# A change to a kernel

A Trainium2 kernel in Tile. Each change is traced through the code before it is run; then its result is given, and at the end why.

## The inputs

From the reference program:

~~~python
D_MODEL = 1024
BATCH = 1
SEQ = 2048
DEPTH = 2
CONV_WIDTH = D_MODEL // 2
CONV_HEADS = 8
CONV_K = 3
POOL_WIDTH = D_MODEL // 2
POOL_WINDOWS = (2, 4, 8, 16)
POOL_GROUPS = len(POOL_WINDOWS)
POOL_GROUP_DIM = POOL_WIDTH // POOL_GROUPS
MIX_WIDTH = CONV_WIDTH + POOL_WIDTH
IN_COLS = 4 * CONV_WIDTH + 2 * POOL_WIDTH
NORM_EPS = 1e-6
kernel_name = "hybrid_shortconv_pool_parallel_adaln"
_drawn_inputs = setup_inputs
def setup_inputs(seed: int = 0) -> dict:
    key = jax.random.key(seed)
    ks = jax.random.split(key, 12)
    f32 = jnp.float32
    x = jax.random.normal(ks[0], (BATCH, SEQ, D_MODEL), f32)
    c = jax.random.normal(ks[1], (BATCH, D_MODEL), f32)
    w_ada = jax.random.normal(ks[2], (DEPTH, D_MODEL, 3 * D_MODEL), f32) * D_MODEL ** -0.5
    b_ada = 0.01 * jax.random.normal(ks[3], (DEPTH, 3 * D_MODEL), f32)
    g_pre = 1.0 + 0.02 * jax.random.normal(ks[4], (DEPTH, D_MODEL), f32)
    w_in = jax.random.normal(ks[5], (DEPTH, D_MODEL, IN_COLS), f32) * D_MODEL ** -0.5
    w_conv = jax.random.normal(ks[6], (DEPTH, CONV_K, CONV_WIDTH), f32) * CONV_K ** -0.5
    w_pool = jax.random.normal(ks[7], (DEPTH, POOL_GROUPS, POOL_GROUP_DIM, POOL_GROUP_DIM), f32) * POOL_GROUP_DIM ** -0.5
    pool_scale = 1.0 + 0.1 * jax.random.normal(ks[8], (DEPTH, POOL_WIDTH), f32)
    w_out = jax.random.normal(ks[9], (DEPTH, MIX_WIDTH, D_MODEL), f32) * MIX_WIDTH ** -0.5
    g_post = 1.0 + 0.02 * jax.random.normal(ks[10], (DEPTH, D_MODEL), f32)
    return {"x": x, "c": c, "w_ada": w_ada, "b_ada": b_ada, "g_pre": g_pre, "w_in": w_in,
            "w_conv": w_conv, "w_pool": w_pool, "pool_scale": pool_scale,
            "w_out": w_out, "g_post": g_post}
def setup_inputs(seed=0):
    import zlib
    import numpy as np
    out = dict(_drawn_inputs(seed))
    spreads = {}
    factors = {'b_ada': 2.823, 'g_post': 3.656}
    for name, (base, spread) in spreads.items():
        noise = np.random.default_rng([zlib.crc32(name.encode()), seed]).standard_normal(out[name].shape)
        drawn = base * np.exp(spread * noise) if base else spread * noise
        out[name] = __import__('jax').numpy.asarray(drawn.astype(out[name].dtype))
    for name, factor in factors.items():
        out[name] = (out[name] * factor).astype(out[name].dtype)
    return out
~~~

## The kernel

This version passes the check below. Parts that the changes do not touch are left out, as marked.

~~~python
from contextlib import ExitStack, contextmanager
import concourse.bass as bass
import concourse.tile as tile
from concourse import mybir
from concourse._compat import with_exitstack
F32 = mybir.dt.float32
F32R = mybir.dt.float32r
AF = mybir.ActivationFunctionType
ALU = mybir.AluOpType
P = 128
D = 1024
T = 2048
DEPTH = 2
KT = D // P
KH = KT // 2
HS = 512
# ... lines 17 to 19 left out
NCG = 4
# ... lines 21 to 26 left out
EXTRA = (2, 6)
@with_exitstack
def trunk(ctx: ExitStack, tc: tile.TileContext, xt, c, wada, vec, rcp, win, wupt, wpool, wout, out):
    nc = tc.nc
    const = ctx.enter_context(tc.tile_pool(name="const", bufs=1))
    slots = ctx.enter_context(tc.tile_pool(name="slots", bufs=1))
    held = {}
    @contextmanager
    def working(t, r, n, w, v):
        with ExitStack() as st:
            for name, bufs in (("t", t), ("r", r), ("l", n), ("w", w), ("v", v)):
                if bufs:
                    held[name] = st.enter_context(tc.tile_pool(name=name + str(t), bufs=bufs, reuse_waits="tile"))
# ... lines 40 to 45 left out
    def half(name, dtype=F32):
        return held["r"].tile([P, HS], dtype, tag="r", name=name)
    def landing(name, dtype=F32):
        return held["l"].tile([P, HS], dtype, tag="l", name=name)
    def slot(i, shape, name, dtype=F32R):
        return slots.tile(shape, dtype, tag=f"q{i}", name=name)
# ... lines 52 to 71 left out
    wu = {
        (l, g): dram.tile([P, KT, P], F32, name=f"wu{l}_{g}") for l in range(DEPTH) for g in range(NCG)
    }
    x1 = [dram.tile([P, KT, TB], F32, name=f"x1_{b}") for b in range(NB)]
    yin = {(l, b): dram.tile([P, KT, TB], F32, name=f"yin{l}_{b}") for l in range(DEPTH) for b in range(NB)}
    late = [dram.tile([P, KH, 3, HS], F32, name=f"late{n}") for n in range(DEPTH * NB)]
    sums = {
        (l, n): dram.tile([P, 2, 4, KH * P], F32R, name=f"sums{l}_{n}") for l in range(DEPTH) for n in range(3 * NCG)
    }
    ysp = {
        (l, b): dram.tile([P, KT, TB], F32, name=f"ysp{l}_{b}") for l in range(DEPTH) for b in range(NB)
# ... lines 83 to 85 left out
    E2, E1 = 0.7, 1.22
    class Work:
        def __init__(self):
# ... lines 89 to 113 stand in the diff
        else:
            e_hi.tensor_copy(hi, src)
        e_lo.tensor_tensor(lo, src, hi.bitcast(F32), op=ALU.subtract)
    class Weights:
# ... lines 118 to 138 stand in the diff
    def load_first(src, dst, raw, defer):
        raw = raw.rearrange("p (a b) -> p a b", b=P)
        nc.sync.dma_start(raw, src)
        parts = [
            lambda n=n: split(raw[:, n * KH : (n + 1) * KH], dst[n][:, 0], dst[n][:, 1], nc.scalar, nc.gpsimd)
            for n in range(2)
        ]
        parts[0]()
        defer.append(parts[1])
# ... lines 148 to 152 left out
    def ada_fin(l, kind, k0, k1):
# ... lines 154 to 156 left out
        nc.vector.tensor_tensor(mod[:, l, s], mod[:, l, s], vecs[:, l, V_ADA + s.start : V_ADA + s.stop], op=ALU.add)
        if kind == 1:
            nc.vector.scalar_tensor_tensor(
                apre[:, l, ks], mod[:, l, s], 1.0, vecs[:, l, V_PRE + k0 : V_PRE + k1], op0=ALU.add, op1=ALU.mult
            )
        elif kind == 2:
            nc.vector.tensor_tensor(gg[:, l, ks], mod[:, l, s], vecs[:, l, V_POST + k0 : V_POST + k1], op=ALU.mult)
    def ada_task(l, j):
        w = []
        def load():
            for n in range(2):
                w.append(landing("adaw"))
                nc.sync.dma_start(w[n], wada[l, j][:, n * HS : (n + 1) * HS])
        def steps():
            for n, m in enumerate((mod, mod2)):
                nc.vector.scalar_tensor_tensor(
# ... lines 173 to 184 stand in the diff
        nc.vector.scalar_tensor_tensor(r, a, 1.5, r, op0=ALU.add, op1=ALU.mult)
    def rsqrt_steps(ps, n, r):
        v = half("rs_v")[:, :n]
        a = half("rs_a")[:, :n]
        nc.scalar.activation(a, ps, AF.Ln, bias=epsc)
        nc.scalar.activation(v, ps, AF.Identity, bias=epsc)
# ... lines 191 to 193 left out
        yield 3 * E2
    def rsqrt_short(ps, n, r, between=None):
        for i, _ in enumerate(rsqrt_steps(ps, n, r)):
            if i == 0 and between is not None:
                between()
        return r
    def mean_split(acc):
        ah, al = half("ah", F32R), half("al", F32R)
        split(acc, ah, al, nc.scalar, nc.vector)
        return ah, al
    def mean_mm(parts):
        ps = aux("ps_stat")
        for i in range(2):
            nc.tensor.matmul(ps, lhsT=ones, rhs=parts[i], start=i == 0, stop=i == 1)
        return ps
    def add_square(accs, s, src):
        if s not in accs:
            accs[s] = half("acc")
            nc.scalar.activation(accs[s], src, AF.Square)
            return 0
        q = half("sq")
        nc.scalar.activation(q, src, AF.Square)
        nc.vector.tensor_tensor(accs[s], accs[s], q, op=ALU.add)
        return E2
# ... lines 218 to 227 left out
    xstat = {}
    ry = {}
    def x_stat_task(b, s, k, accs, later):
        t = []
        def load():
# ... lines 233 to 245 stand in the diff
        nc.scalar.activation(hi, u, AF.Identity, bias=mod[:, l, k : k + 1])
    def prenorm_lo(hi, lo, l, k, u):
        nc.vector.scalar_tensor_tensor(lo, u, mod[:, l, k : k + 1], hi.bitcast(F32), op0=ALU.add, op1=ALU.subtract)
    PASSES = ((0, 0), (0, 1), (1, 0))
    def mm_k(ws, ps, rhs, k, first, last, passes=PASSES, end=(1, 0)):
        for wi, ri in passes:
            for s in range(len(ps)):
                nc.tensor.matmul(
                    ps[s],
                    lhsT=ws[k // KH][:, wi, k % KH, :],
                    rhs=rhs(k, ri, s),
                    start=first and (wi, ri) == PASSES[0],
# ... lines 258 to 263 left out
    def mix_task(l, g, n, later):
        raw = []
        def load():
            raw.append(landing("wupt"))
            nc.sync.dma_start(raw[0].rearrange("p (a b) -> p a b", b=P), wupt[l, g][:, n * KH : (n + 1) * KH])
        def steps():
            ps = aux("ps_wu")
            for k in range(KH):
                o = slice(k * P, (k + 1) * P)
                nc.tensor.matmul(ps[:, o], lhsT=raw[0][:, o], rhs=wp[l][:, g, :], start=True, stop=True)
            def keep():
                t = half("wk")
                nc.scalar.copy(t, ps)
# ... lines 277 to 283 stand in the diff
    def w_src(l, kind, i, half=None):
        w = wu[l, i] if kind == "up" else win[l, COL[kind] + i]
        return w if half is None else w[:, half * KH : (half + 1) * KH]
    def sum_task(l, n, u):
        kind, i = PAIRS[n]
# ... lines 289 to 291 left out
        def load():
            for h in (0, 1):
                rs.append(pair(landing(f"raw{h}", F32R)))
                for row in (1, 0):
                    src = w_src(l, PAIR_OF[kind][row], i)[:, h * KH + 2 * u : h * KH + 2 * u + 2]
                    nc.sync.dma_start(rs[h][:, 1 - row].bitcast(F32).rearrange("p (a b) -> p a b", b=P), src)
        def steps():
            r0, r1 = [t.bitcast(F32) for t in rs]
            x, xh = pair(half("s13", F32R)), pair(half("s13h", F32R))
            xf = x.bitcast(F32)
            tt = nc.vector.tensor_tensor
            a21, a11, a22, a12 = r0[:, 0], r0[:, 1], r1[:, 0], r1[:, 1]
            tt(xf[:, 0], a21, a22, op=ALU.add)
# ... lines 305 to 314 stand in the diff
            dst = sums[l, n]
            nc.gpsimd.dma_start(dst[:, 0, 0:4:2, cols].bitcast(F32), xh.bitcast(F32))
            nc.gpsimd.dma_start(dst[:, 1, 0:4:2, cols].bitcast(F32), xf)
# ... lines 318 to 324 stand in the diff
    IN_ORDER = [(kind, i) for i in range(NCG) for kind in ("ua", "up", "ca", "gp", "ba", "ga")]
    def windows(l, b, g, u):
        nc.vector.tensor_copy(hu[l][:, g, :], u[:, TB : TB + HALO])
        cur, w = u, 1
        while w < WINDOWS[g]:
            nxt = tmp("win")
            lo = 2 * w - 1
            nc.vector.tensor_tensor(nxt[:, lo:], cur[:, lo:], cur[:, lo - w : HALO + TB - w], op=ALU.add)
# ... lines 333 to 335 left out
        if b == 0:
            e = half("edge")[:, :HALO]
            nc.vector.tensor_tensor(e, cur[:, HALO : 2 * HALO], rc[:, g, :], op=ALU.mult)
        nc.vector.scalar_tensor_tensor(pd, pd, 1.0 / w, u[:, HALO:], op0=ALU.mult, op1=ALU.subtract)
# ... lines 340 to 353 left out
    class Later:
        def __init__(self):
            self.now, self.q = 0, []
        def __call__(self, n, f):
            self.q.append((self.now + n, f))
# ... lines 359 to 364 left out
        def flush(self):
            while self.q:
                self.tick()
    def in_phase(l, b, hrhs, tasks, later, started, yplaces, wplaces):
        y = [[None] * NH for _ in range(KT)]
        us, usb, zt, ct = {}, {}, {}, {}
        halves = lambda o, n: range(o, o + n, HS)
# ... lines 372 to 378 stand in the diff
            nc.vector.tensor_copy(u[:, :HALO], hu[l][:, g, :])
            for h, ps in zip(halves(o, n), pss):
                nc.scalar.copy(u[:, HALO + h : HALO + h + HS], ps)
            yield 0.2
            us[g] = yield from windows(l, b, g, u)
        def use_gp(g, o, n, pss):
            m = us[g]
# ... lines 386 to 392 stand in the diff
        def use_ua(i, o, n, pss):
            if o == 0:
# ... lines 395 to 401 stand in the diff
                ct[i] = tmp("cv")
                nc.vector.tensor_copy(zt[i][:, :2], hz[l][:, i, :])
            z = zt[i]
            for h, ps in zip(halves(o, n), pss):
                nc.vector.tensor_tensor(z[:, 2 + h : 2 + h + HS], ps, usb[i][:, h : h + HS], op=ALU.mult)
                yield E2
            if o + n == TB:
                nc.vector.tensor_copy(hz[l][:, i, :], z[:, TB : TB + 2])
            yield from conv(l, i, ct[i][:, o : o + n], z, o, n)
        def use_ba(i, o, n, pss):
            for h, ps in zip(halves(o, n), pss):
                t = ct[i][:, h : h + HS]
                nc.vector.tensor_tensor(t, ps, t, op=ALU.mult)
                yield E2
        def use_ga(i, o, n, pss):
            t = ct[i][:, o : o + n]
# ... lines 418 to 424 stand in the diff
        use = {"up": use_up, "gp": use_gp, "ua": use_ua, "ca": use_ca, "ba": use_ba, "ga": use_ga}
        order = START_ORDER
        pss, wss = started
# ... lines 428 to 434 stand in the diff
            kind, i = order[n]
            for _ in use[kind](i, 0, HS, [pss[n]]):
                pass
        for part in (range(0, 3), range(3, first)):
            ps1 = {n: bank("ps_in") for n in part} if part[0] == 0 else {}
            for n, k in [(n, k) for k in range(KT) for n in part] if ps1 else [(n, k) for n in part for k in range(KT)]:
                if n not in ps1:
# ... lines 442 to 448 stand in the diff
                if part[0]:
                    later.tick()
                    work.run(0.6)
                if k == KT - 1:
                    kind, i = order[n]
                    work.q.append(use[kind](i, HS, HS, [ps1[n]]))
# ... lines 455 to 465 stand in the diff
            m = 2 * (n - first)
            for k in range(KT):
# ... lines 468 to 480 stand in the diff
        later.flush()
        return lambda k: y[k]
    PRODUCTS = (
        ("A11", "B11"), ("S2", "T2"), ("S3", "T3"), ("S1", "T1"), ("A12", "B21"), ("A22", "T4"), ("S4", "B22"),
    )
    EARLY = ("B11", "T2", "T3", "T1")
# ... lines 487 to 499 stand in the diff
                n, (a, _) = m // 7, PRODUCTS[m % 7]
                kind, i = PAIRS[n]
                if a in SUM:
                    ops[m] = slot(ring[m % len(ring)], [P, 2, KH, P], "ws")
                    nc.gpsimd.dma_start(ops[m].rearrange("p a b c -> p a (b c)"), sums[l, n][:, :, SUM[a]])
                else:
                    row, part = QUARTER[a]
                    raws[m] = held["w"].tile([P, HS], F32, tag="w", name="raw")
                    nc.sync.dma_start(
# ... lines 509 to 522 stand in the diff
        def put_y(k, t):
            if k == NCG - 1:
                kept[k] = t
# ... lines 526 to 529 left out
        mult, add = ALU.mult, ALU.add
        tt = nc.vector.tensor_tensor
        def after_a(i, z, second, v, d):
            tt(second[:, hi], v, second[:, hi], op=mult)
            nc.vector.tensor_copy(hz[l][:, i, :], z[:, TB : TB + 2])
            ct[i] = tmp("cv")[:, :TB]
            yield E2 + 0.1
            yield from conv(l, i, ct[i], z, 0, TB)
        def after_b(i, t, second, v):
            tt(t[:, hi], v, t[:, hi], op=mult)
            yield E2
            tt(t, t, second, op=mult)
            put_y(i, t)
            yield E1
        def after_p(i, u, second):
            pd = yield from windows(l, b, i, u)
# ... lines 546 to 553 stand in the diff
        for f in fills[:4]:
# ... lines 555 to 561 stand in the diff
                z = tmp("z")
                nc.vector.tensor_copy(z[:, :2], hz[l][:, i, :])
# ... lines 564 to 570 left out
            for p, (_, hn) in enumerate(PRODUCTS):
                m = 7 * n + p
                load(m + 1 + LOAD)
                ps = bank("ps_in") if p < 4 else (a, c, d)[p - 4]
                for k in range(KH):
                    for wi, ri in PASSES:
                        nc.tensor.matmul(
                            ps, lhsT=ops[m][:, wi, k, :], rhs=h[hn][k][:, ri, :],
                            start=p < 4 and k == 0 and (wi, ri) == (0, 0), stop=k == KH - 1 and (wi, ri) == (1, 0),
                            skip_group_check=p > 3,
                        )
                later.tick()
                free = 2.5
                if n == 0:
                    if p in (0, 1):
                        for f in fills[4 + 4 * p : 8 + 4 * p]:
                            f[1]()
                            free -= E2
                        for f in fills[8 + 4 * p : 12 + 4 * p]:
                            f[0]()
                    opening(p)
# ... lines 592 to 602 stand in the diff
                    c = ps
                    tt(second[:, hi], c, v, op=add)
                    free -= E2
                elif p == 3:
                    d = ps
                    tt(second[:, hi], d, second[:, hi], op=add)
                    free -= E2
                elif p == 4 and kind == "P":
                    nc.scalar.copy(u[:, HALO : HALO + HS], a)
                elif p == 5:
                    tt(second[:, lo], c, v, op=add)
                    free -= E2
                    if kind == "A":
                        tt(second[:, lo], a, second[:, lo], op=mult)
                        free -= E2
                    else:
                        nc.scalar.activation(second, second, AF.Silu)
                    if kind == "B":
                        mix.drain()
                        t = ct[i]
                        tt(t[:, lo], a, t[:, lo], op=mult)
                        free -= E2
                elif p == 6:
                    if kind == "P":
                        tt(u[:, HALO + HS :], d, v, op=add)
                        mix.q.append(after_p(i, u, second))
                    else:
                        tt(v, d, v, op=add)
# ... lines 631 to 638 stand in the diff
        return kept
    OUT_ORDER = [0, 4, 1, 5, 2, 6, 7, 3]
    def log_exp():
        nc.scalar.preload_act_table_set("natural_log_exp_and_others")
    def y_fills(l, b, yplaces):
        y = [[None] * NH for _ in range(KT)]
        raws = {}
        def load(k, s):
            raws[k, s] = landing("yraw")
            nc.sync.dma_start(raws[k, s], yin[l, b][:, k, s * HS : (s + 1) * HS])
        def settle(k, s, kept):
            t = y[k][s] = slot(yplaces[k][s], [P, 2, HS], "y")
            src = kept[k][:, s * HS : (s + 1) * HS] if k in kept else raws.pop((k, s))
            split(src, t[:, 0], t[:, 1], nc.scalar, nc.vector)
        return y, load, settle
    def out_phase(l, b, y, nl, nb, ws, hplaces, lplaces):
        log_exp()
        h = {name: [None] * KH for name in EARLY + LATE}
        hp = iter(hplaces)
        spill = late[l * NB + b]
        tt = nc.vector.tensor_tensor
        accs = {}
# ... lines 661 to 663 left out
        def settle(t, raw):
            split(raw, t[:, 0], t[:, 1], nc.scalar, nc.vector)
        def operands(k):
            xs = []
            def load():
                for kk in (k, k + KH):
                    xs.append(tmp("xin")[:, :TB])
                    nc.sync.dma_start(xs[-1], x_src(nl, kk, nb * TB, TB))
            def steps():
                a, c = xs
                sh = lambda kk: mod[:, nl, kk : kk + 1]
                for t, kk in ((c, k + KH), (a, k)):
                    nc.vector.scalar_tensor_tensor(t, t, apre[:, nl, kk : kk + 1], rn, op0=ALU.mult, op1=ALU.mult)
                    yield E1
                b11, t1, t3, t2 = [place(k, name, hp) for name in ("B11", "T1", "T3", "T2")]
                r1, r3, r2 = [half(n) for n in ("r1", "r3", "r2")]
                nc.scalar.activation(c, c, AF.Identity, bias=sh(k + KH))
# ... lines 681 to 739 stand in the diff
            def load():
                spare[name, k] = landing("late")
                nc.sync.dma_start(spare[name, k], spill[:, k, n])
            def fin():
                t = h[name][k] = slot(p, [P, 2, HS], "h")
                settle(t, spare.pop((name, k)))
            return load, fin
        fills = [fill(n, name, k) for n, name in enumerate(LATE) for k in range(KH)]
        st = {}
        def opening(p):
            if p == 0:
                for _ in evict(KT - 1, ps):
                    pass
            if p == 1:
                st["parts"] = [mean_split(accs.pop(s)) for s in range(NH)]
            if p == 3:
                st["mean"] = [mean_mm(parts) for parts in st["parts"]]
                for s in range(NH):
                    ry[l, b, s] = rsqrt_short(st["mean"][s], HS, half("ry"))
        return h, fills, opening
    def finish_tasks(l, b, later):
        accs = {}
        def task(s, k):
            e = []
            def load():
                e.extend([landing("fin"), landing("fin")])
                nc.sync.dma_start(e[0], ysp[l, b][:, k, s * HS : (s + 1) * HS])
# ... lines 767 to 774 stand in the diff
                nc.gpsimd.dma_start(x1[b][:, k, s * HS : (s + 1) * HS], e[1])
                first = s not in accs
# ... lines 777 to 790 stand in the diff
        log_exp()
        pending = []
        def finish(yg, nt, o, xs, r):
            for q in range(4):
# ... lines 795 to 797 left out
                nc.vector.tensor_tensor(t, t, g, op=ALU.add)
# ... lines 799 to 801 left out
        for part, (po, n) in enumerate(((0, HS), (HS, HS // 2), (HS + HS // 2, HS // 2))):
            o = n0 + po
            if part == 0:
                yg = [wide("yg", n) for _ in range(4)]
            else:
                yg = [half("yg").rearrange("p (a b) -> p a b", b=n) for _ in range(4)]
            acc = half("yacc")[:, :n]
            xs = []
            pst = aux("ps_stat")[:, :n]
# ... lines 811 to 816 stand in the diff
                        ws.settle(2 * j + i // KH + 3)
                    mm_k(
                        [ws.ws[2 * j], ws.ws[2 * j + 1]], [ps],
                        lambda k, ri, s: y[k][po // HS][:, ri, po % HS : po % HS + n], k, i == 0, i == KT - 1,
                    )
                    if part == 2 and j == KT - 1 and i == 5:
                        nc.tensor.matmul(pst, lhsT=onesf, rhs=acc, start=True, stop=False)
                if j == 0 and pending:
                    pending.pop()()
                if part == 0 and j == 3:
                    for q in range(4):
                        xs.append(slot(spare[q], [P, 2, n], "xl", F32) if q < 3 else wide("xl", n))
                        nc.sync.dma_start(xs[q], x_pair(l, q, o, n))
                if part == 2 and j == KT - 1:
                    sq = half("sq")[:, :n]
# ... lines 832 to 835 left out
                else:
                    sq = half("sq")[:, :n]
# ... lines 838 to 855 left out
    def start(l):
# ... lines 857 to 905 left out
        def load_group(n):
# ... lines 907 to 910 left out
            raw = slot((18, 19, 26, 27)[n - 2], [P, D], "raw", F32) if 2 <= n < 6 else tmp("raw")[:, :D]
# ... lines 912 to 950 left out
        for n in range(KT):
# ... lines 952 to 979 left out
            if n == KT - 2:
                parts = half("ah", F32R), half("al", F32R)
# ... lines 982 to 1002 left out
    def out_weights(l, places, raw=None):
        return Weights([wout[l, j][:, n * KH : (n + 1) * KH] for j in range(KT) for n in range(2)], places, raw)
    with working(9, 4, 4, 3, 0):
        with tc.manual_schedule(engines={E.DVE, E.PE, E.Activation}):
            hrhs, started = start(0)
        with tc.manual_schedule():
            later = Later()
            tasks = [mix_task(0, g, n, later) for g in range(1, NCG) for n in range(2)]
            tasks += [ada_task(0, 2 * KT + k) for k in range(KT)]
            tasks += [call_task(lambda: ada_fin(0, 2, 0, KT), 0.3)]
            tasks += [sum_task(0, n, u) for n, u in units]
            tasks += [call_task(lambda: load_wpool(1), 0.1)]
            tasks += [sum_task(1, n, u) for n, u in mine("AB")[: 2 * EXTRA[0]]]
            tasks += [mix_task(1, g, n, later) for g in range(NCG) for n in range(2)]
            accs = {}
            tasks += [x_stat_task(1, s, k, accs, later) for s in range(NH) for k in range(KT)]
            y0 = in_phase(0, 0, hrhs, tasks, later, started, yplaces, wplaces)
# ... lines 1020 to 1025 stand in the diff
            h, fills, opening = out_phase(*blocks[n - 1], y, l, b, ws, hplaces, lplaces)
            ring = wplaces[:2] + yorder[:4] + wplaces[2:3]
            hp = {}
            it = iter(hplaces)
            for k in range(KH):
                for name in ("B11", "T1", "T3", "T2"):
                    hp[name, k] = next(it)
            it = iter(lplaces)
            for name in LATE:
                for k in range(KH):
                    hp[name, k] = next(it)
            later = Later()
            tasks = finish_tasks(*blocks[n - 1], later)
# ... lines 1039 to 1044 left out
            if (l, b) == (1, 0):
                tasks = [sum_task(1, n_, u) for n_, u in sorted(rest)[2 * EXTRA[1] :]] + tasks
# ... lines 1047 to 1049 left out
            old = ring
            after = [old[(nu + m) % len(old)] for m in range(len(old))]
            places = [hp[name, k] for name in EARLY for k in range(KH)]
            late_places = [hp[name, k] for name in LATE for k in range(KH)]
            d = dict(zip(PLACED, places))
# ... lines 1055 to 1057 left out
            if last:
                ws = out_weights(l, after + late_places[:9], lambda: landing("raw"))
            else:
                ws = out_weights(l, after[:3])
            inner = [(k, m) for k, m in PLACED if k != NCG - 1]
            def close(p):
                def f(kept):
                    if p == 0:
                        for q in inner[:4]:
                            y_load(*q)
                        ws.load(2)
                        return 0
                    for q in inner[4 * p - 4 : 4 * p]:
                        y_settle(*q, kept)
                    for q in inner[4 * p : 4 * p + 4]:
                        y_load(*q)
                    return 2.8 + (ws.settle(p - 2) if p > 2 else 0)
                return f
            closing = {p: close(p) for p in range(5)}
            kept = in_seven(l, b, h, fills, opening, tasks, later, old, closing)
# ... lines 1078 to 1082 left out
            if last:
                out_last(l, b, y, ws, late_places[9:])
def kernel(**inputs):
# ... lines 1086 to 1114 left out
    args = [nc.dram_tensor(k, v.shape, F32, kind="ExternalInput").ap() for k, v in arrays.items()]
    args.append(nc.dram_tensor("yt", (D, T), F32, kind="ExternalOutput").ap())
# ... lines 1117 to 1120 left out
~~~

## The check

Each version is built for the chip and then run in the instruction-level simulator with its race detector on. The run must end, and the outputs must be finite and agree with the reference within bounds. A version can fail by a data race, a semaphore race, a deadlock, NaN or inf, wrong values, a read of memory that it has not written, or a refusal by the build. The simulator fills memory that was never written with NaN and refuses most reads of bytes that still belong to an earlier tile. Tile gives a tile its slot at its first write; tiles of one tag take their slots in the order in which the code first writes them, while other ready work may be reordered; a deadlock over slots is found when the kernel is built.

## Change 1, to the kernel above

~~~diff
--- before.py
+++ after.py
@@ -89,25 +89,54 @@
             self.q = []
         def run(self, us):
             while us > 0 and self.q:
-                c = next(self.q[0], None)
+                try:
+                    c = next(self.q[0])
+                except StopIteration:
+                    self.q.pop(0)
+                    continue
                 if c is None:
-                    self.q.pop(0)
-                else:
-                    us -= c
+                    break
+                us -= c
             return us
         def drain(self):
-            self.run(1e9)
-    def queue(tasks, lead):
-        tasks = list(tasks)
-        loaded = 0
-        for i, (_, steps) in enumerate(tasks):
-            while loaded < min(len(tasks), i + lead + 1):
-                tasks[loaded][0]()
-                loaded += 1
-            if i == 0:
-                yield 0.1
-                yield 0.1
-            yield from steps()
+            while self.q:
+                self.run(1e9)
+    class Paced:
+        def __init__(self, tasks, lead, turns):
+            self.tasks, self.lead, self.turns = list(tasks), lead, turns
+            self.left = sum(t[2] for t in self.tasks)
+            self.loaded = self.at = 0
+            self.gen = None
+            self.credit = 0.0
+            self.prime(0)
+        def prime(self, at):
+            while self.loaded < min(len(self.tasks), at + self.lead + 1):
+                self.tasks[self.loaded][0]()
+                self.loaded += 1
+        def run(self, free=1e9):
+            self.credit = min(self.credit + self.left / max(1, self.turns), 4.0)
+            self.turns -= 1
+            if self.turns <= 0:
+                self.credit = 1e9
+            while self.at < len(self.tasks) and self.credit > 0 and free > 0:
+                if self.gen is None:
+                    self.prime(self.at)
+                    self.gen = self.tasks[self.at][1]()
+                try:
+                    c = next(self.gen)
+                except StopIteration:
+                    self.gen = None
+                    self.at += 1
+                    continue
+                if c is None:
+                    break
+                self.credit -= c
+                self.left -= c
+                free -= c
+        def drain(self):
+            self.turns = 0
+            while self.at < len(self.tasks):
+                self.run()
     def split(src, hi, lo, e_hi, e_lo):
         if e_hi is nc.scalar:
             nc.scalar.copy(hi, src)
@@ -118,21 +147,27 @@
         def __init__(self, src, places, raw=None):
             self.src, self.places, self.raws, self.ws = src, places, {}, {}
             self.raw = raw or (lambda: held["w"].tile([P, HS], F32, tag="w", name="raw"))
-            self.loaded = self.settled = 0
+            self.loaded = self.highs = self.settled = 0
         def load(self, upto):
             while self.loaded < min(upto, len(self.src)):
                 m = self.loaded
                 self.raws[m] = self.raw()
                 nc.sync.dma_start(self.raws[m].rearrange("p (a b) -> p a b", b=P), self.src[m])
                 self.loaded += 1
+        def high(self, upto):
+            self.load(upto)
+            while self.highs < min(upto, len(self.src)):
+                m = self.highs
+                self.ws[m] = slot(self.places[m % len(self.places)], [P, 2, KH, P], "ws")
+                nc.scalar.copy(self.ws[m][:, 0], self.raws[m].rearrange("p (a b) -> p a b", b=P))
+                self.highs += 1
         def settle(self, upto):
             us = 0
-            self.load(upto)
+            self.high(upto)
             while self.settled < min(upto, len(self.src)):
                 m = self.settled
-                t = slot(self.places[m % len(self.places)], [P, 2, KH, P], "ws")
-                split(self.raws.pop(m).rearrange("p (a b) -> p a b", b=P), t[:, 0], t[:, 1], nc.scalar, nc.vector)
-                self.ws[m] = t
+                t, raw = self.ws[m], self.raws.pop(m).rearrange("p (a b) -> p a b", b=P)
+                nc.vector.tensor_tensor(t[:, 1], raw, t[:, 0].bitcast(F32), op=ALU.subtract)
                 self.settled += 1
                 us += E2
             return us
@@ -173,12 +208,12 @@
                     w[n], w[n], 1.0, cb[:, n * HS : (n + 1) * HS], op0=ALU.mult, op1=ALU.mult, accum_out=m[:, l, j : j + 1]
                 )
                 yield E2
-        return load, steps
+        return load, steps, 2 * E2
     def call_task(f, us):
         def steps():
             f()
             yield us
-        return lambda: None, steps
+        return (lambda: None), steps, us
     def newton(r, v, a):
         nc.vector.scalar_tensor_tensor(a, v, -0.5, r, op0=ALU.mult, op1=ALU.mult)
         nc.vector.tensor_tensor(a, a, r, op=ALU.mult)
@@ -233,13 +268,24 @@
             t.append(landing("xin"))
             nc.sync.dma_start(t[0], x_src(0, k, b * TB + s * HS, HS))
         def steps():
-            yield add_square(accs, s, t[0])
+            first = s not in accs
+            if first:
+                accs[s] = half("acc")
+            q = accs[s] if first else half("sq")
+            nc.scalar.activation(q, t[0], AF.Square)
+            yield None
+            if not first:
+                nc.vector.tensor_tensor(accs[s], accs[s], q, op=ALU.add)
+                yield E2
             if k == KT - 1:
                 yield from stat_steps(accs.pop(s), (0, b, s), later)
-        return load, steps
+        return load, steps, E2 * ((k > 0) + (k == KT - 1))
     def stat_steps(acc, key, later):
-        parts = mean_split(acc)
-        later(3, lambda: xstat.update({key: mean_mm(parts)}))
+        ah, al = half("ah", F32R), half("al", F32R)
+        nc.scalar.copy(ah, acc)
+        yield None
+        nc.vector.tensor_tensor(al, acc, ah.bitcast(F32), op=ALU.subtract)
+        later(3, lambda: xstat.update({key: mean_mm((ah, al))}))
         yield E2
     def prenorm_hi(hi, l, k, u, r):
         nc.vector.scalar_tensor_tensor(u, u, apre[:, l, k : k + 1], r, op0=ALU.mult, op1=ALU.mult)
@@ -277,7 +323,7 @@
                 nc.gpsimd.dma_start(wu[l, g][:, n * KH : (n + 1) * KH], t.rearrange("p (a b) -> p a b", b=P))
             later(1, keep)
             yield 0.3
-        return load, steps
+        return load, steps, 0.3
     PAIRS = [(kind, i) for i in range(NCG) for kind in ("P", "A", "B")]
     COL = {"ua": UA, "ba": BA, "ca": CA, "ga": GA, "up": UP, "gp": GP}
     PAIR_OF = {"A": ("ua", "ca"), "P": ("up", "gp"), "B": ("ba", "ga")}
@@ -305,10 +351,12 @@
             tt(xf[:, 1], a11, a21, op=ALU.subtract)
             tt(r0[:, 1], xf[:, 0], a11, op=ALU.subtract)
             tt(r1[:, 1], a12, r0[:, 1], op=ALU.subtract)
+            yield 4 * 0.4
+            yield None
             nc.scalar.copy(xh, xf)
             for t in rs:
                 nc.scalar.copy(t[:, 0], t.bitcast(F32)[:, 1])
-            yield 4 * 0.4
+            yield None
             tt(x, xf, xh.bitcast(F32), op=ALU.subtract)
             for t in rs:
                 tt(t[:, 1], t.bitcast(F32)[:, 1], t.bitcast(F32)[:, 0], op=ALU.subtract)
@@ -318,7 +366,7 @@
             for m in range(2):
                 nc.gpsimd.dma_start(dst[:, :, 1 + 2 * m, cols].bitcast(F32), rs[m].bitcast(F32))
             yield E2 + 0.8
-        return load, steps
+        return load, steps, E2 + 2.4
     START_ORDER = [("ua", 0), ("ua", 1)] + [(kind, i) for i in range(2) for kind in ("ca", "ba", "ga")]
     START_ORDER += [(kind, i) for i in range(2) for kind in ("up", "gp")]
     START_ORDER += [(kind, i) for i in range(2, NCG) for kind in ("ua", "up", "ca", "gp", "ba", "ga")]
@@ -372,7 +420,11 @@
         def put_y(k, t, o, n):
             for h in halves(o, n):
                 d = y[k][h // HS] = slot(yplaces[k][h // HS], [P, 2, HS], "y")
-                split(t[:, h - o : h - o + HS], d[:, 0], d[:, 1], nc.scalar, nc.vector)
+                nc.scalar.copy(d[:, 0], t[:, h - o : h - o + HS])
+            yield None
+            for h in halves(o, n):
+                d = y[k][h // HS]
+                nc.vector.tensor_tensor(d[:, 1], t[:, h - o : h - o + HS], d[:, 0].bitcast(F32), op=ALU.subtract)
                 yield E2
         def use_up(g, o, n, pss):
             u = tmp("u")
@@ -386,7 +438,7 @@
             sg = tmp("sgp")[:, :TB]
             for h, ps in zip(halves(o, n), pss):
                 nc.scalar.activation(sg[:, h : h + HS], ps, AF.Silu)
-            yield 0.1
+            yield None
             pool_gate(l, g, m, sg)
             yield E1
             yield from put_y(NCG + g, m, 0, TB)
@@ -395,7 +447,7 @@
                 usb[i] = tmp("ua")
             for h, ps in zip(halves(o, n), pss):
                 nc.scalar.copy(usb[i][:, h : h + HS], ps)
-            yield 0.1
+            yield None
         def use_ca(i, o, n, pss):
             if o == 0:
                 zt[i] = tmp("z")
@@ -418,7 +470,7 @@
             sg = tmp("sga")[:, :n]
             for h, ps in zip(halves(o, n), pss):
                 nc.scalar.activation(sg[:, h - o : h - o + HS], ps, AF.Silu)
-            yield 0.1
+            yield None
             nc.vector.tensor_tensor(t, t, sg, op=ALU.mult)
             yield E1 * n / TB
             yield from put_y(i, t, o, n)
@@ -428,7 +480,7 @@
         first = len(wss)
         work = Work()
         mixes = [mix_task(l, 0, n, later) for n in range(2)]
-        for load, _ in mixes:
+        for load, _, _ in mixes:
             load()
         ws = Weights([w_src(l, *order[n], h) for n in range(first, len(order)) for h in range(2)], wplaces)
         for n in range(first):
@@ -442,7 +494,7 @@
                     ps1[n] = bank("ps_in")
                     work.run(5)
                 if n == 4 and k == 0:
-                    for _, steps in mixes:
+                    for _, steps, _ in mixes:
                         for _ in steps():
                             pass
                 mm_k(wss[n], [ps1[n]], lambda k, ri, s_: hrhs(k, ri, 1), k, k == 0, k == KT - 1)
@@ -455,11 +507,15 @@
                 if n == 4 and k == KT - 1:
                     ws.load(2)
                 if n == 5 and k == KT - 1:
-                    ws.settle(1)
-        work.drain()
-        ws.settle(2)
-        bg = Work()
-        bg.q.append(queue(tasks, 1))
+                    ws.high(1)
+                    ws.load(3)
+                if n == 6:
+                    if k == 3:
+                        ws.settle(1)
+                        ws.high(2)
+                    if k == KT - 1:
+                        ws.settle(2)
+        bg = Paced(tasks, 1, 7 * (len(order) - first) - 4)
         for n in range(first, len(order)):
             kind, i = order[n]
             ps = [bank("ps_in") for _ in range(NH)]
@@ -468,13 +524,15 @@
                 mm_k([ws.ws[m], ws.ws[m + 1]], ps, hrhs, k, k == 0, k == KT - 1)
                 later.tick()
                 free = 1.25
-                if k == 0:
-                    ws.load(m + 4)
-                if k in (3, 5):
-                    free -= ws.settle(m + 3 + k // 5)
+                hh = m + k // KH
+                if k % KH == 0:
+                    ws.high(hh + 3)
+                    ws.load(hh + 5)
+                if k % KH == 1:
+                    free -= ws.settle(hh + 3)
                 free = work.run(free)
-                if k != 7:
-                    bg.run(free)
+                if free > 0:
+                    bg.run(free + 1)
             work.q.append(use[kind](i, 0, TB, ps))
         work.drain()
         bg.drain()
@@ -487,13 +545,13 @@
     LATE = ("B21", "T4", "B22")
     QUARTER = {"A11": (0, 0), "A12": (0, 1), "A22": (1, 1)}
     SUM = {"S1": 0, "S2": 1, "S3": 2, "S4": 3}
-    LOAD, SETTLE = 6, 3
+    LOAD, HIGH, SETTLE = 6, 2, 1
     def in_seven(l, b, h, fills, opening, tasks, later, ring, closing):
         ops, raws = {}, {}
         kept = {}
         ct = {}
         nm = 7 * len(PAIRS)
-        pos = {"load": 0, "settle": 0}
+        pos = {"load": 0, "high": 0, "settle": 0}
         def load(upto):
             while pos["load"] < min(upto, nm):
                 m = pos["load"]
@@ -509,14 +567,22 @@
                         raws[m].rearrange("p (a b) -> p a b", b=P), w_src(l, PAIR_OF[kind][row], i, part)
                     )
                 pos["load"] += 1
+        def high(upto):
+            load(upto)
+            while pos["high"] < min(upto, nm):
+                m = pos["high"]
+                if m in raws:
+                    ops[m] = slot(ring[m % len(ring)], [P, 2, KH, P], "ws")
+                    nc.scalar.copy(ops[m][:, 0], raws[m].rearrange("p (a b) -> p a b", b=P))
+                pos["high"] += 1
         def settle(upto):
             us = 0
-            load(upto)
+            high(upto)
             while pos["settle"] < min(upto, nm):
                 m = pos["settle"]
                 if m in raws:
-                    ops[m] = slot(ring[m % len(ring)], [P, 2, KH, P], "ws")
-                    split(raws.pop(m).rearrange("p (a b) -> p a b", b=P), ops[m][:, 0], ops[m][:, 1], nc.scalar, nc.vector)
+                    raw = raws.pop(m).rearrange("p (a b) -> p a b", b=P)
+                    nc.vector.tensor_tensor(ops[m][:, 1], raw, ops[m][:, 0].bitcast(F32), op=ALU.subtract)
                     us += E2
                 pos["settle"] += 1
             return us
@@ -546,8 +612,9 @@
             pool_gate(l, i, pd, second)
             put_y(NCG + i, pd)
             yield E1
-        mix, bg = Work(), Work()
+        mix = Work()
         load(LOAD)
+        high(HIGH)
         settle(SETTLE)
         for f in fills[:4]:
             f[0]()
@@ -555,7 +622,7 @@
             f[1]()
         for f in fills[4:8]:
             f[0]()
-        bg.q.append(queue(tasks, 2))
+        bg = Paced(tasks, 2, nm - 4 - 9)
         for n, (kind, i) in enumerate(PAIRS):
             final = n == len(PAIRS) - 1
             if kind == "A":
@@ -592,11 +659,12 @@
                 if final and p in closing:
                     free -= closing[p](kept)
                 free -= settle(m + 1 + SETTLE)
+                high(m + 1 + HIGH)
                 if p == 0:
                     a = ps
-                elif p == 1:
                     v = held["v"].tile([P, HS], F32, tag="v", name="v")
                     nc.scalar.copy(v, a)
+                elif p == 1:
                     tt(v, ps, v, op=add)
                     free -= E2
                 elif p == 2:
@@ -631,8 +699,8 @@
                         mix.q.append(after_a(i, z, second, v, d) if kind == "A" else after_b(i, t, second, v))
                     free -= E2
                 free = mix.run(free)
-                if free > 0 and (n or p > 3) and n < len(PAIRS) - 1:
-                    bg.run(free)
+                if (n or p > 3) and n < len(PAIRS) - 1:
+                    bg.run(max(free, 0.1))
         mix.drain()
         bg.drain()
         later.flush()
@@ -681,59 +749,72 @@
                 nc.scalar.activation(b11[:, 0], a[:, :HS], AF.Identity, bias=sh(k))
                 tt(r1, a[:, HS:], a[:, :HS], op=ALU.subtract)
                 yield E2
+                yield None
                 nc.scalar.copy(t1[:, 0], r1)
                 tt(r2, c[:, HS:], r1, op=ALU.subtract)
                 yield E2
-                nc.scalar.copy(t2[:, 0], r2)
                 nc.vector.scalar_tensor_tensor(r3, c[:, HS:], sh(k), a[:, HS:], op0=ALU.subtract, op1=ALU.subtract)
                 yield E2
+                yield None
+                nc.scalar.copy(t2[:, 0], r2)
                 nc.scalar.copy(t3[:, 0], r3)
                 nc.vector.scalar_tensor_tensor(
                     b11[:, 1], a[:, :HS], sh(k), b11[:, 0].bitcast(F32), op0=ALU.add, op1=ALU.subtract
                 )
+                yield E2
+                tt(t1[:, 1], r1, t1[:, 0].bitcast(F32), op=ALU.subtract)
                 yield E2
                 tt(a[:, :HS], c[:, :HS], r2, op=ALU.subtract)
                 yield E2
                 nc.gpsimd.dma_start(spill[:, k, 0], c[:, :HS])
                 nc.gpsimd.dma_start(spill[:, k, 1], a[:, :HS])
                 nc.gpsimd.dma_start(spill[:, k, 2], c[:, HS:])
-                for t, raw in ((t1, r1), (t2, r2), (t3, r3)):
+                for t, raw in ((t2, r2), (t3, r3)):
                     tt(t[:, 1], raw, t[:, 0].bitcast(F32), op=ALU.subtract)
                     yield E2
-            return load, steps
+            return load, steps, 0
         def evict(j, ps):
-            us = 0
             for s in range(NH):
                 t = half("yg")
                 nc.scalar.activation(t, ps[s], AF.Copy, scale=gg[:, l, j : j + 1])
                 nc.gpsimd.dma_start(ysp[l, b][:, j, s * HS : (s + 1) * HS], t)
-                us += add_square(accs, s, ps[s])
-                yield us
+                first = s not in accs
+                if first:
+                    accs[s] = half("acc")
+                q = accs[s] if first else half("sq")
+                nc.scalar.activation(q, ps[s], AF.Square)
+                yield None
+                if not first:
+                    tt(accs[s], accs[s], q, op=ALU.add)
+                    yield E2
         def norm():
             for s in range(NH):
                 yield from rsqrt_steps(xstat.pop((nl, nb, s)), HS, rn[:, s * HS : (s + 1) * HS])
         rn = tmp("rn")[:, :TB]
-        work, bg = Work(), Work()
+        work = Work()
         work.q.append(norm())
-        bg.q.append(queue([operands(k) for k in range(KH)], 1))
+        ops = [operands(k) for k in range(KH)]
+        ops[0][0]()
+        nl_ = 0
         for j in range(KT):
             ps = [bank("ps_out") for _ in range(NH)]
             for n, k in enumerate(range(KT) if j else OUT_ORDER):
-                if n % KH == 0 and j:
-                    ws.load(2 * j + n // KH + 3)
+                hh = 2 * j + n // KH
                 mm_k([ws.ws[2 * j], ws.ws[2 * j + 1]], ps, lambda k, ri, s: y[k][s][:, ri], k, n == 0, n == KT - 1)
                 free = 1.25
+                if n % KH == 0:
+                    ws.high(hh + 3)
+                    ws.load(hh + 5)
                 if n % KH == 1:
-                    free -= ws.settle(2 * j + n // KH + 3)
-                free = work.run(free)
-                if free > 0 and (j or n > 5):
-                    bg.run(free)
-                if n % KH == 0 and not j:
-                    ws.load(2 * j + n // KH + 4)
+                    free -= ws.settle(hh + 3)
+                if n == 6 and j < KH:
+                    work.q.append(ops[j][1]())
+                    if j + 1 < KH:
+                        ops[j + 1][0]()
+                work.run(free)
             if j < KT - 1:
-                work.q.append(evict(j, ps))
+                work.q.insert(0, evict(j, ps))
         work.drain()
-        bg.drain()
         spare = {}
         def fill(n, name, k, it=iter(lplaces)):
             p = next(it)
@@ -767,8 +848,9 @@
                 nc.sync.dma_start(e[1], x_src(l, k, b * TB + s * HS, HS))
             def steps():
                 nc.vector.tensor_tensor(e[0], e[0], ry[l, b, s], op=ALU.mult)
+                yield E2
                 nc.vector.tensor_tensor(e[1], e[1], e[0], op=ALU.add)
-                yield 2 * E2
+                yield E2
                 if l + 1 == DEPTH:
                     nc.gpsimd.dma_start(out_dst(k, b * TB + s * HS, HS), e[1])
                     return
@@ -777,14 +859,15 @@
                 if first:
                     accs[s] = half("xacc")
                 q = accs[s] if first else e[0]
+                yield None
                 nc.scalar.activation(q, e[1], AF.Square)
-                yield 0.1
+                yield None
                 if not first:
                     nc.vector.tensor_tensor(accs[s], accs[s], q, op=ALU.add)
                     yield E2
                 if k == KT - 1:
                     yield from stat_steps(accs.pop(s), (l + 1, b, s), later)
-            return load, steps
+            return load, steps, E2 * (2 + (l + 1 < DEPTH) * ((k > 0) + (k == KT - 1)))
         return [task(s, k) for s in range(NH) for k in range(KT)]
     def out_last(l, b, y, ws, spare):
         n0 = b * TB
@@ -811,6 +894,7 @@
             for j in range(KT):
                 if part == 0 and j:
                     ws.load(2 * j + 6)
+                    ws.high(2 * j + 3)
                 ps = bank("ps_out")[:, :n]
                 for i, k in enumerate(OUT_ORDER if part or j == 0 else range(KT)):
                     if part == 0 and i % KH == 1:
@@ -1020,6 +1104,7 @@
             y = [y0(k) for k in range(KT)]
     with working(5, 8, 6, 3, 2), tc.manual_schedule():
         ws = out_weights(0, wplaces)
+        ws.load(3)
         ws.settle(2)
         for n, (l, b) in enumerate(blocks[1:], 1):
             lplaces = yorder[4:]
~~~

### Trace

1. Hunks in order.
 - `Work.run` treats `None` as a pause. `queue` is replaced by `Paced`, which calls `prime(0)` in its constructor.
 - `Weights` gains `high`, the ACT half of a split. Tags touched are `w`, or `l` where `raw` is `landing("raw")`, and the `q{i}` slots.
 - Tasks return a third item, a cost. `x_stat_task`, `stat_steps`, `sum_task`, `put_y`, `use_gp` and `use_ga` pause between ACT and DVE steps, and `use_ua` after its ACT copies (tags `r`, `t`, `l` and the `q{i}` slots).
 - `in_phase` changes its weight lead and builds `Paced(tasks, 1, ...)` (tag `l`).
 - `in_seven` gets `HIGH, SETTLE = 2, 1`, moves `v` to p=0, and builds `Paced(tasks, 2, nm - 4 - 9)` before its loop (tags `w`, `l`, `v`).
 - `out_phase` reorders operands, starts them at `n == 6`, and puts evictions at the queue's front (tags `t`, `r`). Finish tasks pause more.
 - `out_last` adds a `high`, and one `ws.load(3)` is added before the first `ws.settle(2)`.

2. `Work.drain` and pauses. Could a `None` strand a generator? `while self.q: self.run(1e9)` re-enters until the queue is empty, and `Paced.drain` sets `turns = 0`, so credit is 1e9 on every trip. Both terminate.

3. `Weights` in `in_phase`, tag `w`, 3 buffers. Before the loop, 2 are settled and 3 loaded. At hh=0, `ws.high(3)` and `ws.load(5)` leave raws 2, 3, 4 alive: three. `settle(3)` at k=1 frees raw 2, and at hh=1 `load(6)` holds 3, 4, 5. A middle trip has the same count, and the last is capped by `len(self.src)`. For slots in a ring of 3, `high(m + 3)` after k=0 writes index m+2, whose place was last used by m-1, already multiplied. After k=4, index m+3 takes m's place, when k<4 is finished. This closes.

4. `out_phase` weights. At j=0 the order is `OUT_ORDER`, where n=7 uses k=3, hence ws[0]. `high(4)` at n=4 writes index 3, the place of ws[0] in `after[:3]`. Is that a cycle? The ACT copy waits for PE's n=7 matmul. That matmul needs only y, ws[0], ws[1] and PSUM written by instructions emitted earlier, so PE arrives without the blocked copy. No cycle.

5. `operands`, tag `t`, 5 buffers: rn and two pairs of `xin`. At j=1, n=6, `ops[2][0]()` asks for a third pair while ops[0] still has its spills to emit. By the yields, ops[0] has passed its `a` subtract at n=5, and `work.run` at the same n=6 emits the spill DMAs. At j=2 the release comes at n=7. Between those points nothing on ACT or DVE needs a later SP load (`ws.high` runs at n=0 and 4), so the SP queue waits and then moves. This closes.

6. Tag `r`, 4 buffers, in `in_phase`. `x_stat_task` now holds `sq` across a pause. After `stat_steps` on trip i, ah and al live until the tick of trip i+3; acc appears at i+1 and sq at i+2. That is 4 at the end of i+2, and `later.tick()` at i+3 emits `mean_mm` before `work.run` can emit `edge`. An `edge` on i+1 or i+2 sees at most ah, al, acc. It fits exactly.

7. `in_seven` weights. `high(m + 1 + HIGH)` comes after `settle(m + 1 + SETTLE)`. At m=0, 7 are loaded, 2 settled, 3 high, and only A11, A12, A22 and their like use tag `w`, three of seven products. Positions mod 7 are 0, 4, 5; a window of settled-to-loaded (six wide at most) holds no more than three. `v` at p=0 reads `a`, set on the preceding line; its two-deep tag rotates per pair. Fine.

8. `Paced` inside `in_seven`. When are the first task loads emitted, and do they have landing room? The printed order is:
 - `for f in fills[4:8]: f[0]()` — four `landing("late")` tiles;
 - `bg = Paced(tasks, 2, nm - 4 - 9)` — its constructor runs `self.prime(0)`, whose loop goes to `min(len(self.tasks), 0 + 2 + 1)` = 3 tasks.

 A finish task's load does `e.extend([landing("fin"), landing("fin")])`; a sum task's takes `raw0` and `raw1`. Three tasks therefore request 6 landings. The earlier version put a lazy generator in `bg.q`, first advanced under `(n or p > 3)`, hence at n=0, p=4, after all fills were settled.

9. Count against tag `l`. `working(5, 8, 6, 3, 2)` gives `l` 6 buffers. First writes in code order on the SP queue:
 - fills 4–7: four slots;
 - tasks 0–2: six tiles, of which two take the free slots and four wait for fills 4–7;
 - at n=0, p=0: `f[1]()` of `fills[4:8]` settles those four, so the waiting four task tiles get slots. All 6 are now held by tasks 0–2;
 - still at p=0: `f[0]()` of `fills[8:12]` requests four more landings. None is free.

10. Who frees one? Only the steps of task 0, 1 or 2, which read their landings. They are emitted by `bg.run(max(free, 0.1))`, guarded by `(n or p > 3)`, so not before p=4. In front of them, at p=1, stand `f[1]()` of `fills[8:12]`: `settle(t, spare.pop((name, k)))`, a `split` with a copy on `nc.scalar` and a subtract on `nc.vector`, each reading one of the four unloaded landings.

11. The circle: SP's load of fill 8 waits for a task landing; its release needs task 0's vector operations (`tensor_tensor(e[0], e[0], ry...)`, or the sum task's adds), which sit behind fill 8's vector subtract; that subtract waits for fill 8's load. The Trainium skill's PSUM page states that the VectorE and ScalarE queues are strict FIFO, so nothing slips past. The code runs under `tc.manual_schedule()`, so the vector stream keeps code order too. Could PE or another engine release it? Task 0's tiles have no reader emitted earlier, so no.

12. Could the left-out lines after `tasks = finish_tasks(...)` change the count? They may extend the list. Escape would need the first three tasks to hold at most five landings in every block; the printed kinds at the front, finish and sum, each hold two. For block (1, 0) any prefix printed is sum tasks. The `in_phase` use is harmless: lead 1 with 4 landings, and the two mix landings ahead of it are already consumed at n=4.

13. Forecast. The weight leads, the `xin` wait and the `r` count close. The early priming in `in_seven` fills all six landings with tasks that run only after the fills waiting for those landings. That cycle does not depend on timing and precedes any output, so a deadlock over slots is expected, found at build.

Verdict before the run: it deadlocks (chance of passing: 6 in 100).

### Result

The version deadlocked.

~~~text
DeadlockException: Deadlock detected!
Tile late_3759 (needed by I-3760, InstDMACopy from kernel.py::823) is waiting for a slot of tag 'l' of pool 'l5' (bufs=6); all of that tag's slots are held by fin_3717, fin_3718, fin_3721, fin_3722, fin_3725, fin_3726.
If the tiles on a line above must be live at the same time, raise bufs= for their tag or give some of them another tag.
  line 1202, in kernel: with tile.TileContext(nc) as tc:
~~~

## Trying a fix

Steps 8 to 11 found it: late_3759 is the first load of fills[8:12], and the six fin tiles of tag 'l' in pool 'l5' (bufs=6) are the three tasks primed by the constructor's self.prime(0). Priming must wait until the fills are settled; run already primes.

~~~diff
--- before.py
+++ after.py
@@ -109,5 +109,4 @@
             self.gen = None
             self.credit = 0.0
-            self.prime(0)
         def prime(self, at):
             while self.loaded < min(len(self.tasks), at + self.lead + 1):
~~~

The first bg.run in in_seven stands at n=0, p=4, after fills[8:12] are settled at p=1, so three tasks then find six free landings. In in_phase priming moves to the first run, where two tasks fit in four. The remaining risk is the tail: y_load takes four landings in the final pair, so the paced tasks must be finished within 73 runs although each None ends one. The two runs beyond the 71 turns should suffice. Chance of passing: 79 in 100.

The patched version deadlocked.

~~~text
DeadlockException: Deadlock detected!
Tile yraw_5520 (needed by I-5521, InstDMACopy from kernel.py::715) is waiting for a slot of tag 'l' of pool 'l5' (bufs=6); all of that tag's slots are held by raw0_5387, raw0_5398, raw0_5492, raw1_5390, raw1_5401, raw1_5495.
If the tiles on a line above must be live at the same time, raise bufs= for their tag or give some of them another tag.
  line 1201, in kernel: with tile.TileContext(nc) as tc:
~~~

### A second try, on top of the first

The first fault is gone: late_3759 is no longer named, and a shortage it hid now shows. The message puts yraw_5520 behind raw0/raw1 of three sum tasks, six of six slots. Each None ends a bg.run, costs exhaust free, and no bg.run stands in the last pair; closing's y_load precedes bg.drain. The slip was set off by the pauses and pacing, so the drain must precede closing. The same place holds another: at m=77 raws 81 and 82 hold two of three 'w' slots. Where ws uses 'w', ws.load(2) needs two more; raw 81 is now settled only at p=3, since SETTLE is 1, but y_settle at p=2 needs SP loads behind the second. Loading one there suffices; ws.settle(2) loads the other at p=4.

~~~diff
--- before.py
+++ after.py
@@ -657,4 +657,5 @@
                     opening(p)
                 if final and p in closing:
+                    bg.drain()
                     free -= closing[p](kept)
                 free -= settle(m + 1 + SETTLE)
@@ -1150,5 +1151,5 @@
                         for q in inner[:4]:
                             y_load(*q)
-                        ws.load(2)
+                        ws.load(1)
                         return 0
                     for q in inner[4 * p - 4 : 4 * p]:
~~~

Draining at p=0 of the final pair emits the readers of every task landing before y_load asks for four, and later drains find nothing left. One ws raw brings tag 'w' to exactly three; the second comes after raw 81 is settled. The new risk is a burst of task steps without later.tick, but stats hold few of eight 'r' slots. Left-out lines around the task list and the end of the loop remain the main doubt. Chance of passing: 74 in 100.

The patched version passed the check.

The pass confirms that the two patches suffice together in the simulator; the patched version was not run on a chip. They cure the waits, but `ws.load(1)` was never tested alone. That pauses and spent `free` left three tasks holding the six landings rests on a partly left-out task list. Given up are the early priming, also in `in_phase`, and the lead of the second weight load, which now comes at p=4 of closing instead of p=0; leftover tasks are all emitted before closing. A `bg.prime(0)` at p=2 could restore some of the lead.

## Why change 1 failed

The deciding rule, from the messages and the code, is that a slot frees only after its tile's readers. Where an instruction ahead of those readers in the manually scheduled order of their engine needs a load, that load cannot wait for that slot. Before the change the lazy `queue` generator, first advanced at p=4, protected the fills.

The second deadlock obeys the same rule at the other end of `in_seven`: a prefetched task keeps its landings until its steps are emitted, so a drain after `closing` comes too late for `y_load`. Pacing spreads the steps but does not promise that they finish before the last pair.

The count of tag `w` follows it too. `SETTLE` was 3 before the change, so `settle(m + 1 + SETTLE)` at m=78 settled raw 81 at p=1, ahead of the `y_settle` calls of p=2. This third wait is read from the code; no message shows it.

On a chip. The build stops while the instructions are being ordered, so no program exists and nothing reaches a chip.

The trace in hindsight. The verdict before the run was right, by the right cause: steps 8 to 11 decided it.

One sentence of step 5 is false: "At j=2 the release comes at n=7". On that step's own start, with `norm()` already finished, j=2 reaches only the subtract into `t1` at n=7. The subtract into `a` follows at j=3, n=3, and the spills are emitted at n=4. The step's no-cycle finding survives, because `ws.load(hh + 5)` leads `ws.high(hh + 3)` by two.

Step 6's timing is not established either. `bg.run(free + 1)` still has time left after the last `yield E2` of `stat_steps`, so where `credit` is also left `Paced.run` starts the next task in the same trip: `acc` then appears at i and `sq` at i+1, and an `edge` at i+2 would see four live tiles, not three. The printed lines do not fix the credit at that point.

The trace also stopped short of the last pair. Step 2 shows that the drain ends, but not that it stands before the loads of `closing`. Step 7 counts the raws of `in_seven` in tag `w` and leaves out those that `ws.load(2)` adds in the final pair. Where `ws` uses tag `w`, the "Fine" of step 7 and the finding of step 13 that the weight leads close therefore do not hold there, by the printed order.

Steps 3 and 12 lean on left-out lines: the length of `wplaces`, and the list's additions. The holders in the first message settle step 12 for the block that stopped. The patched version's pass settles the no-deadlock findings of steps 3 to 6 for the simulator, and that of step 7 with `ws.load(1)` in place.

To carry over. When a lazily started prefetch becomes an eager one, or the steps that read its tiles are emitted later, count its tiles with every other load of that tag up to the last instruction that reads them, at the end of the phase as well as at its start. Check that no load needed ahead of that reader in engine order has to take one of the same slots.
